# A change to a kernel

A Trainium2 kernel in raw Bass. Each change is traced through the code before it is run; then its result is given, and at the end why.

## The inputs

From the reference program:

~~~python
D_MODEL = 1024
BATCH = 1
SEQ = 512
DEPTH = 1
DEC_BATCH = 1
DEC_SEQ = 1024
PAST_LEN = 128
HEAD_DIM = 64
H_A = 8
KV_A = 2
G_A = H_A // KV_A
H_B = 8
KV_B = 2
G_B = H_B // KV_B
D_A = H_A * HEAD_DIM
D_B = H_B * HEAD_DIM
D_MIX = D_A + D_B
IN_COLS = (H_A + 2 * KV_A + H_B + 2 * KV_B) * HEAD_DIM
WINDOW = 128
BLOCK = 128
KSPAN = BLOCK + 2 * WINDOW
NUM_BUCKETS = 32
MAX_DISTANCE = 128
GRID_W = 64
ROPE_THETA = 10000.0
AX_PAIRS = HEAD_DIM // 4
N_EXPERTS = 16
CAPACITY_FACTOR = 2
D_EXPERT = 512
D_PLE = 256
EPS = 1e-6
NEG = -1e30
kernel_name = "hymba_hybrid_encoder_ec_moe"
_drawn_inputs = setup_inputs
def setup_inputs(seed: int = 0) -> dict:
    key = jax.random.key(seed)
    ks = jax.random.split(key, 24)
    f = jnp.float32
    def nrm(k, shape, scale):
        return jax.random.normal(k, shape, f) * scale
    def gain(k, shape):
        return 1.0 + 0.02 * jax.random.normal(k, shape, f)
    return {
        "x_prompt": nrm(ks[0], (BATCH, SEQ, D_MODEL), 1.0),
        "x_sample": nrm(ks[1], (DEC_BATCH, DEC_SEQ, D_MODEL), 1.0),
        "p_prompt": nrm(ks[2], (DEPTH, BATCH, SEQ, D_PLE), 1.0),
        "p_sample": nrm(ks[3], (DEPTH, DEC_BATCH, DEC_SEQ, D_PLE), 1.0),
        "g_attn": gain(ks[4], (DEPTH, D_MODEL)),
        "w_in": nrm(ks[5], (DEPTH, D_MODEL, IN_COLS), D_MODEL ** -0.5),
        "sink_a": nrm(ks[6], (DEPTH, H_A), 0.5),
        "rel_bias": nrm(ks[7], (NUM_BUCKETS, H_A), 0.5),
        "gq_b": gain(ks[8], (DEPTH, HEAD_DIM)),
        "gk_b": gain(ks[9], (DEPTH, HEAD_DIM)),
        "g_out_a": gain(ks[10], (DEPTH, D_A)),
        "g_out_b": gain(ks[11], (DEPTH, D_B)),
        "w_out": nrm(ks[12], (DEPTH, D_MIX, D_MODEL), D_MIX ** -0.5),
        "g_ffn": gain(ks[13], (DEPTH, D_MODEL)),
        "w_router": nrm(ks[14], (DEPTH, D_MODEL, N_EXPERTS), D_MODEL ** -0.5),
        "w_gate": nrm(ks[15], (DEPTH, N_EXPERTS, D_MODEL, D_EXPERT), D_MODEL ** -0.5),
        "w_up": nrm(ks[16], (DEPTH, N_EXPERTS, D_MODEL, D_EXPERT), D_MODEL ** -0.5),
        "w_down": nrm(ks[17], (DEPTH, N_EXPERTS, D_EXPERT, D_MODEL), D_EXPERT ** -0.5),
        "g_ple": gain(ks[18], (DEPTH, D_MODEL)),
        "w_ple_gate": nrm(ks[19], (DEPTH, D_MODEL, D_MODEL), D_MODEL ** -0.5),
        "w_ple_proj": nrm(ks[20], (DEPTH, D_PLE, D_MODEL), D_PLE ** -0.5),
        "g_final": gain(ks[21], (D_MODEL,)),
    }
def setup_inputs(seed=0):
    import zlib
    import numpy as np
    out = dict(_drawn_inputs(seed))
    spreads = {}
    factors = {'sink_a': 8.0,
     'gq_b': 4.538,
     'gk_b': 4.208,
     'g_out_a': 4.457,
     'g_out_b': 4.335,
     'g_ffn': 4.518,
     'g_ple': 8.0,
     'g_final': 2.746}
    for name, (base, spread) in spreads.items():
        noise = np.random.default_rng([zlib.crc32(name.encode()), seed]).standard_normal(out[name].shape)
        drawn = base * np.exp(spread * noise) if base else spread * noise
        out[name] = __import__('jax').numpy.asarray(drawn.astype(out[name].dtype))
    for name, factor in factors.items():
        out[name] = (out[name] * factor).astype(out[name].dtype)
    return out
~~~

## The kernel

This version passes the check below. Parts that the changes do not touch are left out, as marked.

~~~python
from contextlib import ExitStack
import numpy as np
import concourse.bass as bass
from concourse import mybir
F32 = mybir.dt.float32
F32R = mybir.dt.float32r
U32 = mybir.dt.uint32
ALU = mybir.AluOpType
ACT = mybir.ActivationFunctionType
AX = mybir.AxisListType
P = 128
T_SAMPLE, T_PROMPT = 1024, 512
TOKENS = T_SAMPLE + T_PROMPT
TILES = TOKENS // P
SAMPLE_TILES = T_SAMPLE // P
D = 1024
KC = D // P
HD = 64
HEADS = 8
KV = 2
GROUP = HEADS // KV
QKV = 2 * (HEADS + 2 * KV) * HD
QK_B = (HEADS + KV) * HD
BANK = 512
# ... lines 25 to 29 left out
EXPERTS = 16
# ... lines 31 to 36 left out
class Arena:
    def __init__(self, nc, ctx, stage, kept=None):
        self.nc, self.ctx, self.stage = nc, ctx, stage
        self.held, self.kept, self.before = [], kept, None
# ... lines 41 to 51 left out
    def sem(self, name):
        self.held.append(self.nc.alloc_semaphore(f"{self.stage}_{name}"))
        return self.held[-1]
# ... lines 55 to 57 left out
        self.kept.before = self
# ... lines 59 to 63 left out
    def sems(self, name, n):
        return [self.sem(f"{name}{i}") for i in range(n)]
# ... lines 66 to 76 left out
class Weights:
    def __init__(self, a, name, chunks, cols, ring, hi=None, lo=None, raw=None):
        self.chunks, self.cols, self.ring = chunks, cols, ring
# ... lines 80 to 82 left out
        self.landed = a.sems(f"{name}_landed", ring)
# ... lines 84 to 90 left out
    def high(self, act, k):
        act.wait_ge(self.landed[k % self.ring], 16 * (k // self.ring + 1))
        act.activation(self.hi[:, k, :], self.raw[:, k % self.ring, :], ACT.Copy).then_inc(self.hi_made, 1)
# ... lines 94 to 131 left out
def project_inputs(nc, kept, unit, x, xT, w_in, g_attn, gqk, rope, rel_bias, hot, outside, qT_d, kT_d, v_d, rel_rows_d, rel_d, ahead):
    RING = 4
    FEED = 3
    ROUNDS = 5
    with ExitStack() as ctx:
        a = Arena(nc, ctx, "proj", kept)
        ident, ident_r = unit.f32, unit.r
        sb, sem, sems = a.sb, a.sem, a.sems
# ... lines 140 to 145 left out
        w_hi = sb("w_hi", [P, KC, QKV], F32R)
        w_lo = sb("w_lo", [P, KC, QKV], F32R)
        g_col = sb("g_col", [P, KC])
        gqk_s = sb("gqk_s", [P, 2, HD])
        nhalf = sb("nhalf", [P, HEADS + KV])
        by, plus = sb("by", [P, 3]), sb("plus", [P, 3])
# ... lines 152 to 167 left out
        p_out = a.ps("p_out", [P, 2, QKV])
        p_qk = a.ps("p_qk", [P, 2, 4, P])
        gqk_all = sb("gqk_all", [P, 2, HD])
        bias = BiasRows(a, p_qk[0:HEADS, 0].rearrange("p a c -> p (a c)"))
        w_raw = sb("w_raw", [P, RING, QKV])
        w_landed = sems("w_landed", RING)
# ... lines 174 to 180 stand in the diff
            sem(n) for n in ("squared", "scaled", "meaned", "rooted", "head_meaned"))
        h_hi_made, h_lo_made, mm_done = sem("h_hi_made"), sem("h_lo_made"), sem("mm_done")
        act_step, dve_step, rinvh_made = sem("act_step"), sem("dve_step"), sem("rinvh_made")
# ... lines 184 to 198 left out
        def qa(s):
            return p_out[:, s, 2 * BANK:QKV]
# ... lines 201 to 203 left out
        def _(sp):
            def load_w(k):
                if k >= RING:
                    sp.wait_ge(w_lo_made, k - RING + 1)
                sp.dma_start(w_raw[:, k % RING, :], w_in[k * P:(k + 1) * P, :]).then_inc(w_landed[k % RING], 16)
            def load_xT(t, s):
# ... lines 210 to 213 left out
                rows = slice(row, row + P) if isinstance(t, int) else bass.ds(row, P)
                sp.dma_start(xT_sb[:, s].rearrange("p k q -> p (k q)"), xT[rows, :]).then_inc(xT_landed[s], 16)
            def load_x(t, s):
# ... lines 217 to 220 left out
                rows = slice(row, row + P) if isinstance(t, int) else bass.ds(row, P)
# ... lines 222 to 235 left out
                ahead.store_keys(sp, kT[:].bitcast(F32), bass.ds(row, P))
            def load_first_xT(ks, landed):
                cols = slice(ks.start * P, ks.stop * P)
# ... lines 239 to 246 stand in the diff
            load_xT(1, 1)
            bias.load(sp, rel_bias, hot, outside)
            load_w(3)
            load_x(0, 0)
            load_w(4)
            load_w(5)
            load_x(1, 1)
            load_w(6)
            load_w(7)
# ... lines 256 to 266 left out
            with sp.Fori(1, TILES // 2 - 1) as i:
# ... lines 268 to 280 left out
        def _(pool):
            unit.make(pool)
            pool.memset(nhalf[:], -0.5).then_inc(pool_consts, 1)
            for n, (scale, add) in enumerate(((1.0, EPS), (SCALE ** -2, EPS * SCALE ** -2), (EPS, EPS * EPS))):
                pool.memset(by[:, n:n + 1], scale).then_inc(pool_consts, 1)
                pool.memset(plus[:, n:n + 1], add).then_inc(pool_consts, 1)
            pool.wait_ge(pool_consts, 7)
            def root(t, s):
                pool.wait_ge(squared, t + 1)
                pool.tensor_tensor(mean[:, s, :], ss[:, s, :].broadcast_to([P, 3]), by[:], ALU.mult).then_inc(scaled, 1)
# ... lines 291 to 306 left out
            pool.tensor_scalar(gqk_s[:, 0, :], gqk_all[:, 0, :], SCALE, 0.0, ALU.mult, ALU.add).then_inc(consts, 1)
            pool.tensor_scalar(gqk_s[:, 1, :], gqk_all[:, 1, :], 1.0, 0.0, ALU.mult, ALU.add).then_inc(consts, 1)
            root_heads(0, 0)
            root_heads(1, 1)
            with pool.Fori(1, TILES // 2) as i:
# ... lines 312 to 315 left out
        def _(act):
            def high(t, s):
# ... lines 318 to 320 left out
                act.activation(h_hi[:, s, :, :], xT_sb[:, s], ACT.Copy).then_inc(h_hi_made, 1)
            def square(t, s):
# ... lines 323 to 325 left out
                if not isinstance(t, int) or t >= 2:
                    act.wait_ge(scaled, t - 1)
                act.activation(sq[:], x_sb[:, s, :], ACT.Square, scale=D ** -0.5, accum_out=ss[:, s, :]).then_inc(squared, 1)
# ... lines 329 to 340 stand in the diff
                act.wait_ge(rooted, t + 1)
                if not isinstance(t, int) or t >= 2:
                    act.wait_ge(v_stored[s], (t - s) * 8)
                act.activation(v_sb[:, s, :], vba(s), ACT.Copy, scale=rinv[:, s, 0:1]).then_inc(act_step, 1)
            def post(t, s):
# ... lines 346 to 348 left out
                act.activation(k_hl[:, 0:KV, 0, :], ka(s).rearrange("p (h d) -> p h d", d=HD), ACT.Copy,
                               scale=rinv[:, s, 0:1]).then_inc(act_step, 1)
                act.wait_ge(mm_done, t * 3 + 3)
                act.activation(q_hl[:, 0:HEADS, 0, :], qa(s).rearrange("p (h d) -> p h d", d=HD), ACT.Copy,
                               scale=rinv[:, s, 1:2]).then_inc(act_step, 1)
                act.wait_ge(dve_step, t * V_STEPS + V_ROT)
                act.activation(q_hl[:, HEADS:, 0, :], qg[:, 0:BANK].rearrange("p (h d) -> p h d", d=HD),
                               ACT.Copy).then_inc(act_step, 1)
                act.activation(k_hl[:, KV:, 0, :], qg[:, BANK:].rearrange("p (h d) -> p h d", d=HD),
                               ACT.Copy).then_inc(act_step, 1)
            def copy_out(t, s):
                for r in range(ROUNDS):
# ... lines 361 to 364 left out
                        act.wait_ge(k_stored, t * 64)
                    out = qT[:, 4 * r:4 * r + 4, :] if r < 4 else kT[:]
                    act.activation(out, p_qk[:, (s + r) % 2, :, :], ACT.Copy).then_inc(qk_copied, 1)
# ... lines 368 to 381 stand in the diff
            bias.spread(act, rel_rows_d, rel_d)
            post_middle(0, 0)
            post(0, 0)
# ... lines 385 to 395 left out
            with act.Fori(1, TILES // 2 - 1) as i:
# ... lines 397 to 401 left out
        def _(dve):
# ... lines 403 to 405 left out
                                  ALU.subtract).then_inc(h_lo_made, 1)
            def low_w(k):
                dve.wait_ge(w_hi_made, k + 1)
# ... lines 409 to 420 stand in the diff
                    return t * V_STEPS + n
                def heads(ap, n):
                    return ap.rearrange("p (h d) -> p h d", h=n)
# ... lines 424 to 428 left out
                dve.tensor_tensor(heads(qn[:], HEADS + KV), heads(qkb(s), HEADS + KV),
                                  rinvh[:].unsqueeze(2).broadcast_to([P, HEADS + KV, HD]),
                                  ALU.mult).then_inc(dve_step, 1)
# ... lines 432 to 434 left out
                dve.tensor_tensor(heads(qg[:, 0:BANK], HEADS), heads(qn[:, 0:BANK], HEADS),
                                  gqk_s[:, 0:1, :].broadcast_to([P, HEADS, HD]), ALU.mult)
                dve.tensor_tensor(heads(qg[:, BANK:], KV), heads(qn[:, BANK:], KV),
                                  gqk_s[:, 1:2, :].broadcast_to([P, KV, HD]), ALU.mult).then_inc(dve_step, 1)
# ... lines 439 to 442 left out
                dve.tensor_tensor(heads(qn[:], n), heads(qg[:], n),
                                  cs[:, bass.ds(t, 1), 0:HD].broadcast_to([P, n, HD]), ALU.mult).then_inc(dve_step, 1)
                sin = cs[:, bass.ds(t, 1), HD:].rearrange("p a (j e) -> p a j e", e=2)
                for odd in range(2):
                    dve.tensor_tensor(pairs(rot[:], n, odd), pairs(qg[:], n, 1 - odd),
                                      sin[:, :, :, odd].broadcast_to([P, n, HD // 2]),
                                      ALU.mult).then_inc(dve_step, 1)
# ... lines 450 to 452 left out
                dve.scalar_tensor_tensor(out=k_hl[:, 0:KV, 1, :], in0=heads(ka(s), KV), scalar=rinv[:, s, 0:1],
                                         in1=k_hl[:, 0:KV, 0, :].bitcast(F32), op0=ALU.mult,
                                         op1=ALU.subtract).then_inc(dve_step, 1)
                dve.wait_ge(act_step, t * A_STEPS + A_Q_HI)
                dve.scalar_tensor_tensor(out=q_hl[:, 0:HEADS, 1, :], in0=heads(qa(s), HEADS), scalar=rinv[:, s, 1:2],
                                         in1=q_hl[:, 0:HEADS, 0, :].bitcast(F32), op0=ALU.mult,
# ... lines 459 to 465 left out
            def low_first(made, ks, out):
                dve.wait_ge(made, 1)
                dve.tensor_tensor(h_lo[:, 0, ks, :], xT_sb[:, 0, ks], h_hi[:, 0, ks, :].bitcast(F32),
# ... lines 469 to 483 stand in the diff
            def step(t, s, last=False):
                if not last:
                    low(t + 1, 1 - s)
                post(t, s)
            with dve.Fori(1, TILES // 2 - 1) as i:
# ... lines 489 to 493 left out
        def _(pe):
            PASSES = ((h_hi, w_hi), (h_hi, w_lo), (h_lo, w_hi))
            def chunk(s, c, first, last, after=None):
                cols = slice(c * BANK, (c + 1) * BANK)
# ... lines 498 to 504 left out
                    mm.then_inc(mm_done, 1)
            def first_products():
                pe.wait_ge(first_lo_made, 1)
# ... lines 508 to 517 stand in the diff
                        bias.look_up(pe)
                    fed = k - 2
                    if 0 <= fed < FEED:
                        if fed == 0:
                            pe.wait_ge(h_lo_made, 2)
                        for c in range(QKV // BANK):
                            chunk(1, c, fed, fed + 1)
                for c in range(QKV // BANK):
# ... lines 526 to 569 left out
class AttentionAhead:
    def __init__(self, nc, held, rel_d, sink, g_mix, qT_d, kT_d, v_d):
# ... lines 572 to 587 left out
        self.q_stored, self.k_stored, self.v_stored = (
            held.sem("q_stored"), held.sem("k_stored"), held.sems("v_stored", 2))
# ... lines 590 to 650 left out
def attend(nc, kept, unit, qT_d, kT_d, v_d, ahead, mixed_d, w_next, out_w, ring, ring_low, following):
    with ExitStack() as ctx:
        a = Arena(nc, ctx, "attend", kept)
        ident, ident_r = unit.f32, unit.r
        sb, sem, sems = a.sb, a.sem, a.sems
# ... lines 656 to 661 left out
        T, N, FIRST_PROMPT = T_SAMPLE, TILES, SAMPLE_TILES
# ... lines 663 to 685 left out
        p_t = a.ps("p_t", [P, 2, 4, P])
# ... lines 687 to 690 left out
        late_turned, late_copied = sem("late_turned"), sems("late_copied", 2)
        next_turned, next_hi, next_lo = sem("next_turned"), sem("next_hi"), sem("next_lo")
        nsink_made = sem("nsink_made")
        kb_landed = sems("kb_landed", KV)
        q_landed, w_landed = sems("q_landed", 2), sems("w_landed", 2)
# ... lines 696 to 699 left out
        t_done = sem("t_done")
        t_out = sems("t_out", 2)
# ... lines 702 to 712 left out
        z_made, e_made, den_made, share_made = sem("z_made"), sem("e_made"), sem("den_made"), sems("share_made", 2)
# ... lines 714 to 721 left out
                eng.wait_ge(late_turned, r + 1)
                copy(late_qT[:, 4 * r:4 * r + 4, :] if r < 4 else late_kT[:], (p_o, p_ot)[bank][:]).then_inc(late_copied[bank], 1)
        SPLIT_ORDER = (5, 6, 7, 0, 1, 2, 3, 4)
# ... lines 725 to 731 stand in the diff
        def edges(first, last):
            return (1 if first else 0), (2 if last else 3)
        def is_start(i):
# ... lines 735 to 739 left out
        def run(engine, tile):
            with engine.Fori(0, (SAMPLE_TILES - 2) // 2) as m:
# ... lines 742 to 744 left out
            for i in range(FIRST_PROMPT, N):
                tile(prompt, i, i % 2, i == FIRST_PROMPT, i == N - 1)
        @block.sync
        def _(sp):
            def load(i, s, first, last):
# ... lines 750 to 752 left out
                src = lambda at, size: slice(at, at + size) if isinstance(i, int) else bass.ds(at, size)
# ... lines 754 to 760 left out
                sp.dma_start(ka[s][:, :, lo * P:hi * P].bitcast(F32),
                             kT_d[:, 0:2 * KV, src(start, (hi - lo) * P)]).then_inc(w_landed[s], 16)
# ... lines 763 to 831 left out
        def _(pe):
            def scores(part, i, s, head, first, last):
# ... lines 834 to 838 left out
                elif head == 0:
                    pe.wait_ge(q_landed[s], (i - s) * 8 + 16 * s)
                    pe.wait_ge(w_landed[s], (i - s) * 16 + 32 * s)
# ... lines 842 to 861 left out
            def turn(part, i, head, first, last):
                pe.wait_ge(exp_done, i * 16 + head + 1)
                lo, hi = edges(first, last) if head < HEADS else (0, 4)
                for r in range(part.rounds(head)):
                    n = part.round_of(head, r)
                    if not (is_start(i) and n < 2):
                        pe.wait_ge(t_out[n % 2], part.half(i) + n // 2)
# ... lines 869 to 871 left out
                    last_mm.then_inc(t_done, 1)
# ... lines 873 to 885 left out
            def values_b(part, i, j):
                if j == 3:
                    for b in range(2):
                        pe.wait_ge(t_out[b], part.half(i + 1))
# ... lines 890 to 904 left out
            def tile(part, i, s, first, last):
                start = is_start(i)
                for j in range(2 * HEADS):
# ... lines 908 to 919 left out
                    if HEADS + 3 <= j < HEADS + 6:
# ... lines 921 to 923 left out
                        if j == HEADS + 3:
                            for b in range(2):
                                pe.wait_ge(t_out[b], part.half(i) + HEADS // 2)
# ... lines 927 to 944 left out
            def product_next():
                w_hi, w_lo = w.hi, w.lo
# ... lines 947 to 965 left out
        def copy_turned(eng, bank, part, i, head, first, last, copy):
            kv, g = head % HEADS // GROUP, head % GROUP
            for r in range(part.rounds(head)):
# ... lines 969 to 971 left out
                eng.wait_ge(t_done, part.ago(i) + n + 1)
                if head < HEADS:
# ... lines 974 to 976 left out
                    copy(pT_a[:, lo:hi, kv, g, :], p_t[:, bank, lo:hi, :]).then_inc(t_out[bank], 1)
                else:
                    if head < HEADS + 2 and not is_start(i):
                        eng.wait_ge(pv_done[B], i)
                    copy(pT_b[:, 4 * r:4 * r + 4, kv, g, :], p_t[:, bank, :, :]).then_inc(t_out[bank], 1)
# ... lines 982 to 992 left out
        def _(act):
            def copy(out, in_):
                return act.activation(out, in_, ACT.Copy)
            def exponentials(part, i, s, head, first, last):
                lo, hi = edges(first, last)
                act.wait_ge(ntop_done, i * 16 + head + 1)
                if head >= 4:
                    act.wait_ge(t_done, part.ago(i) + part.round_of(head - 4) + part.rounds(head - 4))
                elif not is_start(i):
                    old = ahead_of(part, first)
                    act.wait_ge(t_done, old.ago(i) - (old.per_tile - old.round_of(head + 12) - old.rounds(head + 12)))
# ... lines 1004 to 1038 left out
            def high_next(t):
# ... lines 1040 to 1042 left out
                act.activation(following.m_hi[:, t, :, :], next_mT, ACT.Copy).then_inc(next_hi, 1)
# ... lines 1044 to 1051 left out
        def _(dve):
# ... lines 1053 to 1073 left out
            def rows(i, g):
                dve.wait_ge(o_turned[g], i + 1)
                dve.wait_ge(share_made[g], i + 1)
                dve.tensor_tensor(o[g][:].rearrange("p (k g) d -> p g k d", k=KV),
                                  p_ot[:].rearrange("p g (k d) -> p g k d", k=KV),
                                  share[g][:].rearrange("p (k g) -> p g k", k=KV).unsqueeze(3)
                                  .broadcast_to([P, GROUP, KV, HD]), ALU.mult).then_inc(o_made[g], 1)
# ... lines 1081 to 1084 left out
            def normalise(i, g):
                dve.wait_ge(rooted[g], i + 1)
                dve.wait_ge(stored[g], i * 16 + 16)
                dve.scalar_tensor_tensor(out=mixed[g][:], in0=o[g][:].rearrange("p h d -> p (h d)"),
                                         scalar=rinv[g][:], in1=g_all[:, g, :], op0=ALU.mult,
                                         op1=ALU.mult).then_inc(mixed_made[g], 1)
# ... lines 1091 to 1181 left out
class ExpertsStart:
    SPLIT = 3
    def __init__(self, nc, kept, ctx, ring, raw_landed, expert_rows, ident_r, late, inputs_low):
        a = Arena(nc, ctx, "edge", kept)
        low = nc.sbuf_base
        S = 2 * T_SAMPLE // EXPERTS
        self.w_hi, self.w_lo = (a.sb(n, [P, self.SPLIT, FC, BANK], F32R) for n in ("w_hi", "w_lo"))
# ... lines 1189 to 1191 left out
        self.p_t = a.ps("p_t", [P, 2, BANK])
        self.hi_made, self.lo_made, self.t_done, self.t_out, self.x_hi_made, self.ple_out = (
            kept.sem(n) for n in ("hi_made", "lo_made", "t_done", "t_out", "x_hi_made", "ple_out"))
# ... lines 1195 to 1222 left out
def mix_and_route(nc, kept, open_block, start, unit, inputs, out_w, ring, g_ffn, w_router, pT, w_pp, acc_d, h_d, ple_d, gates, slots,
# ... lines 1224 to 1229 left out
    with ExitStack() as ctx:
        a = Arena(nc, ctx, "mix", kept)
        ident, ident_r = unit.f32, unit.r
        sb, sem, sems = a.sb, a.sem, a.sems
        w_hi, w_lo = out_parts(out_w)
# ... lines 1235 to 1385 left out
        def _(act):
# ... lines 1387 to 1415 left out
            def split_p(t):
# ... lines 1417 to 1420 left out
                act.activation(pT_hi[:, t % AHEAD], pT_sb[:, t], ACT.Copy).then_inc(pT_hi_made, 1)
            def out_p(t):
# ... lines 1423 to 1426 left out
                act.activation(ple[:, t % AHEAD, :], p_big[:, s, :], ACT.Copy).then_inc(ple_out, 1)
# ... lines 1428 to 1455 left out
        def _(dve):
# ... lines 1457 to 1473 left out
            def norm(t, s):
# ... lines 1475 to 1479 left out
                dve.scalar_tensor_tensor(out=h_sb[:, s, :], in0=x1[:, s, :], scalar=rinv[:, s, :], in1=g_all[:],
                                         op0=ALU.mult, op1=ALU.mult).then_inc(h_made, 1)
# ... lines 1482 to 1484 left out
            def affinity(t):
# ... lines 1486 to 1490 left out
                dve.tensor_scalar(aff[:], e_r[:], share[:], None, ALU.mult).then_inc(aff_made, 1)
# ... lines 1492 to 1535 left out
            def merge(group, col, apart, at_least):
# ... lines 1537 to 1548 left out
                dve.tensor_tensor(delta[:], delta[:], first_wins[:], ALU.mult).then_inc(merged, 1)
# ... lines 1550 to 1712 left out
class TailInputs:
    X = 4
    def __init__(self, kept, ring, ring_r):
# ... lines 1716 to 1718 left out
        self.x_landed, self.g_landed = kept.sems("tail_x_landed", self.X), kept.sem("g_ple_landed")
# ... lines 1720 to 1726 left out
        for cols, landed in ((slice(0, BANK), self.first_landed), (slice(BANK, D), self.x_landed[0])):
            sp.dma_start(self.x[:, 0, cols], acc_d[0:P, cols]).then_inc(landed, 16)
def experts(nc, kept, block, start, unit, h_d, acc_d, w_gate, w_up, w_down, gates, slots, ring, raw_landed, expert_rows, w_pg, pg_hi, pg_lo, pg_raw,
            g_ple, following, ple_stored):
    S, R = 2 * T_SAMPLE // EXPERTS, 2 * T_PROMPT // EXPERTS
    E = EXPERTS
    SPLIT, PER = start.SPLIT, 6
    UNITS = PER * E
    X_ROUNDS, H_ROUNDS = 3, 2
    ROUNDS = X_ROUNDS + H_ROUNDS
    with ExitStack() as ctx:
        a = Arena(nc, ctx, "moe", kept)
        ident, ident_r = unit.f32, unit.r
        sb, sem = a.sb, a.sem
# ... lines 1741 to 1743 left out
        w_hi, w_lo, xT_hi, xT_lo, p_t = start.w_hi, start.w_lo, start.xT_hi, start.xT_lo, start.p_t
        xT_r, called = sb("xT_r", [P, KC, R]), sb("called", [P, 1])
# ... lines 1746 to 1753 left out
        hi_made, lo_made, t_done, t_out, x_hi_made = (
# ... lines 1755 to 1764 left out
        def is_int(e):
            return isinstance(e, int)
        def first_unit(e):
            return 0 if is_int(e) and e == 0 else e * PER - 2
        def first_pair(e):
            return 0 if is_int(e) and e == 0 else e * (PER // 2) - 1
        def units(e):
            if is_int(e) and e == 0:
                return [(j, j, j) for j in range(4)]
            if is_int(e) and e == E:
                return [(4, UNITS - 2, 4), (5, UNITS - 1, 5)]
            return [(j, e * PER - 2 + j, 4 + j) for j in range(PER)]
        def inside(e):
            return not is_int(e) or 0 <= e < E
        def later(e, n):
            return not is_int(e) or e >= n
        def x_round(e):
            return 0 if is_int(e) and e == 0 else e * ROUNDS - H_ROUNDS
        def h_round(e):
            return (E - 1) * ROUNDS + X_ROUNDS if is_int(e) and e == E - 1 else e * ROUNDS + 2 * X_ROUNDS
        def down_done(e):
            return UNITS - 1 if is_int(e) and e == E - 1 else e * PER + PER + 3
        def is_last(e):
# ... lines 1788 to 1800 stand in the diff
            def step(e):
                for j, n, at in units(e):
                    if is_int(n) and n < RAW:
                        continue
                    src = expert_unit(w_gate, w_up, w_down, e if is_int(e) else sp.snap(e), j)
                    sp.wait_ge(pair_done, (n - RAW) // 2 + 1 if is_int(n) else
                               first_pair(e) + j // 2 - RAW // 2 + 1)
# ... lines 1808 to 1814 stand in the diff
            for done in ple_stored:
                sp.wait_ge(done, 16 * TILES // len(ple_stored))
# ... lines 1817 to 1823 stand in the diff
            sp.wait_ge(ys_added, 16 * E)
            following.load_first(sp, acc_d)
            sp.wait_ge(following.x_landed[0], 16)
# ... lines 1827 to 1829 left out
        def _(pool):
            def gather(e):
                pool.wait_ge(t_done, x_round(e - 1) + X_ROUNDS)
                expert_rows.gather_sample(pool, e)
                expert_rows.gather_prompt(pool, e)
            def scatter(e, half):
                y, added, rows, col = ((ys, ys_added, S, e), (yr, yr_added, R, PROMPT_ROW + e))[half]
                if e == E - 1:
# ... lines 1838 to 1846 left out
            for e in range(E - 2):
                if e + 3 < E:
# ... lines 1849 to 1862 left out
        def _(act):
            def split_pg(k):
                act.wait_ge(pg_landed, 32)
                act.wait_ge(following.g_landed, 16)
                act.activation(pg_hi[:, k, :], pg_raw[:, k, :], ACT.Copy, scale=following.g[:, k:k + 1]).then_inc(
                    pg_hi_made, 1)
            def split(e, t):
# ... lines 1870 to 1875 left out
                act.activation(w_hi[:, at % SPLIT], raw[:, at % RAW], ACT.Copy).then_inc(hi_made, 1)
            def x_high(e):
                for r in range(2):
                    act.wait_ge(t_done, x_round(e) + r + 1)
                    act.activation(xT_hi[:, 4 * r:4 * r + 4, :], p_t[:, r, :].rearrange("p (k c) -> p k c", c=S),
                                   ACT.Copy).then_inc(x_hi_made, 1)
# ... lines 1882 to 1886 left out
            def silu_prompt(e):
# ... lines 1888 to 1890 left out
                act.activation(silu_r[R:2 * R, :], p_gu[0:R, :], ACT.Silu).then_inc(silu_made, 1)
            def hidden_high(e):
                act.wait_ge(t_done, h_round(e) + 1)
                act.activation(hidden_parts(e)[0][:], p_t[:, 1, :].rearrange("p (f c) -> p f c", c=S), ACT.Copy).then_inc(
                    h_hi_made, 1)
            def hidden_prompt(e):
# ... lines 1897 to 1902 stand in the diff
                    act.activation(called[:], ident[:, 0:1], ACT.Silu)
                split(e, 4)
                for k in PG_OF.get(e, ()) if is_int(e) else ():
# ... lines 1906 to 1908 left out
                if is_int(e) and e == 0:
                    x_high(1)
                split(e, 6)
                if is_last(e):
                    split(e, 7)
                    hidden_high(e)
                    silu_prompt(e)
# ... lines 1916 to 1922 stand in the diff
                    split(e, 8)
                hidden_high(e)
            split(0, 2)
            over_steps(act, step)
            step(E - 1)
        @block.vector
        def _(dve):
            def split_pg(k):
                dve.wait_ge(pg_hi_made, k + 1)
                dve.scalar_tensor_tensor(out=pg_lo[:, k, :], in0=pg_raw[:, k, :], scalar=following.g[:, k:k + 1],
                                         in1=pg_hi[:, k, :].bitcast(F32), op0=ALU.mult, op1=ALU.subtract).then_inc(
                                             pg_lo_made, 1)
            def split(e, t):
# ... lines 1936 to 1939 left out
                dve.tensor_tensor(w_lo[:, at % SPLIT], raw[:, at % RAW], w_hi[:, at % SPLIT].bitcast(F32),
                                  ALU.subtract).then_inc(lo_made, 1)
            def x_low(e):
                for r in range(2):
                    dve.wait_ge(x_hi_made, e * 2 + r + 1)
                    dve.tensor_tensor(xT_lo[:, 4 * r:4 * r + 4, :], p_t[:, r, :].rearrange("p (k c) -> p k c", c=S),
                                      xT_hi[:, 4 * r:4 * r + 4, :].bitcast(F32), ALU.subtract).then_inc(t_out, 1)
            def x_prompt(e):
                dve.wait_ge(t_done, x_round(e) + X_ROUNDS)
                dve.tensor_copy(xT_r[:], p_t[:, 0, :].rearrange("p (k c) -> p k c", c=R)).then_inc(t_out, 1)
            def multiply_sample(e):
                dve.wait_ge(silu_made, e * 2 + 1)
                dve.wait_ge(unit_done, first_unit(e) + 4)
                dve.tensor_tensor(hid_s[:], p_u[:], silu_s[:], ALU.mult).then_inc(mul_made, 1)
            def multiply_prompt(e):
                dve.wait_ge(silu_made, e * 2 + 2)
                dve.tensor_tensor(hid_r[:], p_gu[R:2 * R, :], silu_r[R:2 * R, :], ALU.mult).then_inc(mul_made, 1)
            def hidden_low_sample(e):
                hi, lo = hidden_parts(e)
                dve.wait_ge(h_hi_made, e + 1)
                dve.tensor_tensor(lo[:], p_t[:, 1, :].rearrange("p (f c) -> p f c", c=S), hi[:].bitcast(F32),
                                  ALU.subtract).then_inc(t_out, 1)
            def hidden_prompt(e):
                dve.wait_ge(t_done, h_round(e) + 2)
                dve.tensor_copy(hT_r[:], p_t[:, 0, 0:FC * R].rearrange("p (f c) -> p f c", c=R)).then_inc(t_out, 1)
            def weigh(e, q):
                if q < 2:
                    dve.wait_ge(unit_done, down_done(e) + q)
                    y, added, rows, src, col = ys, ys_added, slice(0, S), p_y[:, q, :], 0
                else:
                    dve.wait_ge(pair_done, e * 3 + 5 if not is_int(e) or e < E - 1 else UNITS // 2)
                    y, added, rows, col = yr, yr_added, slice((q - 2) * R, (q - 1) * R), PROMPT_ROW
# ... lines 1972 to 1974 left out
                elif q % 2 == 0 and later(e, 1):
                    dve.wait_ge(added, e * 16)
                gate = gates[rows, col + e:col + e + 1] if is_int(e) else gates[rows, bass.ds(e + col, 1)]
                dve.tensor_scalar(y[:, q % 2 * BANK:(q % 2 + 1) * BANK], src, gate, None, ALU.mult).then_inc(weighed, 1)
            def step(e):
                split(e, 3)
                split(e, 4)
                for k in PG_OF.get(e, ()) if is_int(e) else ():
                    split_pg(k)
                split(e, 5)
                multiply_sample(e)
# ... lines 1986 to 1992 stand in the diff
                    return
                split(e, 6)
                multiply_prompt(e)
                x_low(e + 1)
                if inside(e - 1):
                    split(e, 7)
                    weigh(e - 1, 0)
                    x_prompt(e + 1)
# ... lines 2001 to 2006 left out
            def last_step():
                e = E - 1
                split(e, 3)
                split(e, 4)
                for k in PG_OF[e]:
# ... lines 2012 to 2032 left out
        def _(pe):
            def turn_x(e):
                pe.wait_ge(xs_landed, e * 16 + 16)
                if later(e, 1):
                    pe.wait_ge(t_out, x_round(e))
                pe.sem_inc(pe_turn, 1)
                for r in range(2):
# ... lines 2040 to 2042 left out
                    mm.then_inc(t_done, 1)
            def turn_x_prompt(e):
                pe.wait_ge(xr_landed, e * 16 + 16)
                pe.wait_ge(t_out, x_round(e) + 1)
# ... lines 2047 to 2050 left out
                mm.then_inc(t_done, 1)
            def turn_hidden_sample(e):
                pe.wait_ge(mul_made, e * 2 + 1)
                pe.wait_ge(t_out, h_round(e) - 1)
# ... lines 2055 to 2058 left out
                mm.then_inc(t_done, 1)
            def turn_hidden_prompt(e):
                pe.wait_ge(mul_made, e * 2 + 2)
                pe.wait_ge(t_out, h_round(e))
# ... lines 2063 to 2066 left out
                mm.then_inc(t_done, 1)
# ... lines 2068 to 2084 left out
            def gate_up(e, half):
                if half == 0:
                    pe.wait_ge(t_out, x_round(e) + X_ROUNDS - 1)
# ... lines 2088 to 2094 left out
            def gate_up_prompt(e, half):
                at = units(e)[2 * half][2]
                if half == 0:
                    pe.wait_ge(t_out, x_round(e) + X_ROUNDS)
# ... lines 2099 to 2103 left out
            def down(e, j):
                pe.wait_ge(t_out, h_round(e) + (1 if is_last(e) else H_ROUNDS))
# ... lines 2106 to 2110 left out
            def down_prompt(e):
                at = units(e + 1)[-2][2]
                if is_last(e):
                    pe.wait_ge(t_out, h_round(e) + H_ROUNDS)
# ... lines 2115 to 2154 left out
def embed_out(nc, kept, block, start, unit, acc_d, ple_d, w_hi, w_lo, inputs, g_final, y):
    X = inputs.X
    with ExitStack() as ctx:
# ... lines 2158 to 2160 left out
        sb, sem, sems = under.sb, a.sem, a.sems
# ... lines 2162 to 2170 left out
        x_landed, e_landed = inputs.x_landed, sems("e_landed", 2)
        IN, OUT = 0, 1
        squared, meaned, rooted = sems("squared", 2), sems("meaned", 2), sems("rooted", 2)
# ... lines 2174 to 2176 left out
        y_stored, first_turned = sems("y_stored", 2), sem("first_turned")
# ... lines 2178 to 2242 left out
        def _(act):
# ... lines 2244 to 2253 left out
            def high(t):
# ... lines 2255 to 2257 left out
                for n, k in enumerate(parts(t)):
# ... lines 2259 to 2262 left out
                    act.activation(h_hi[:, s, k, :], p_T[:, k, :], ACT.Copy).then_inc(hi_made, 1)
            def sigmoid(t):
# ... lines 2265 to 2268 left out
                act.activation(gate[:], p_out[:, t % 2, :], ACT.Sigmoid,
                               scale=rinv[:, IN, t % 2:t % 2 + 1]).then_inc(gated, 1)
# ... lines 2271 to 2289 left out
            def last():
# ... lines 2291 to 2294 left out
                for h in range(2):
                    cols = slice(h * BANK, (h + 1) * BANK)
                    act.wait_ge(mm_done, 2 * t + 1 + h)
                    act.activation(gate[:, cols], p_out[:, t % 2, cols], ACT.Sigmoid,
                                   scale=rinv[:, IN, t % 2:t % 2 + 1]).then_inc(half_gated, 1)
# ... lines 2300 to 2312 left out
                act.activation(y_sb[:, t % 2, BANK:], gate[:, BANK:], ACT.Copy,
                               scale=rinv[:, OUT, t % 2:t % 2 + 1]).then_inc(half_y_made, 1)
# ... lines 2315 to 2318 left out
        def _(dve):
# ... lines 2320 to 2325 left out
            def out(t):
# ... lines 2327 to 2332 left out
                dve.tensor_tensor(x3[:], gate[:], e_sb[:, s, :], ALU.mult).then_inc(scaled, 1)
                dve.wait_ge(scaled, t + 1)
                dve.tensor_tensor(x3[:], x3[:], x_sb[:, t % X, :], ALU.add).then_inc(x3_made, 1)
            def final(t):
# ... lines 2337 to 2342 left out
                dve.scalar_tensor_tensor(out=y_sb[:, s, :], in0=x3[:], scalar=rinv[:, OUT, s:s + 1], in1=gf_all[:],
                                         op0=ALU.mult, op1=ALU.mult).then_inc(y_made, 1)
            def last():
# ... lines 2346 to 2349 left out
                for h in range(2):
                    cols = slice(h * BANK, (h + 1) * BANK)
                    dve.wait_ge(half_gated, h + 1)
                    dve.tensor_tensor(x3[:, cols], gate[:, cols], e_sb[:, t % 2, cols], ALU.mult).then_inc(half_scaled, 1)
# ... lines 2354 to 2359 left out
                    dve.tensor_tensor(gate[:, cols], x3[:, cols], gf_all[:, cols], ALU.mult).then_inc(half_gained, 1)
# ... lines 2361 to 2367 left out
                dve.scalar_tensor_tensor(out=half_v[:], in0=half_v[:], scalar=half_y[:], in1=half_y[:], op0=ALU.mult,
                                         op1=ALU.mult).then_inc(half_newton, 1)
# ... lines 2370 to 2524 left out
~~~

## The check

Each version is built for the chip and then run in the instruction-level simulator with its race detector on. The run must end, and the outputs must be finite and agree with the reference within bounds. A version can fail by a data race, a semaphore race, a deadlock, NaN or inf, wrong values, a read of memory that it has not written, or a refusal by the build. The simulator fills memory that was never written with NaN and refuses most reads of bytes that still belong to an earlier tile.

## Change 1, to the kernel above

~~~diff
--- before.py
+++ after.py
@@ -174,7 +174,8 @@
         gqk_landed = sem("gqk_landed")
         g_landed, consts = sem("g_landed"), sem("consts")
         w_hi_made, w_lo_made = sem("w_hi_made"), sem("w_lo_made")
-        block_hi_made, block_lo_made = sem("block_hi_made"), sem("block_lo_made")
+        BLOCKS, BY_BLOCKS = QKV // BANK, 3
+        block_hi_made, block_lo_made, block_landed = sem("block_hi_made"), sem("block_lo_made"), sems("block_landed", BLOCKS - 1)
         first_xT_landed, first_hi_made, first_lo_made = sem("first_xT_landed"), sem("first_hi_made"), sem("first_lo_made")
         xT_landed, x_landed, cs_landed = sems("xT_landed", 2), sems("x_landed", 2), sem("cs_landed")
         squared, scaled, meaned, rooted, head_meaned = (
@@ -239,8 +240,11 @@
                 sp.dma_start(xT_sb[:, 0].rearrange("p k q -> p (k q)")[:, cols], xT[0:P, cols]).then_inc(landed, 16)
             load_first_xT(slice(0, KC // 2), first_xT_landed)
             sp.dma_start(g_col[:], g_attn).then_inc(g_landed, 16)
-            load_w(0)
-            sp.wait_ge(first_xT_landed, 16)
+            for c in range(BLOCKS):
+                cols = slice(c * BANK, (c + 1) * BANK)
+                sp.dma_start(w_raw[:, 0, cols], w_in[0:P, cols]).then_inc(
+                    w_landed[0] if c == BLOCKS - 1 else block_landed[c], 16)
+            sp.wait_ge(block_landed[0], 16)
             load_w(1)
             load_w(2)
             load_first_xT(slice(KC // 2, KC), xT_landed[0])
@@ -329,12 +333,15 @@
             def high_w(k):
                 act.wait_ge(w_landed[k % RING], 16 * (k // RING + 1))
                 act.activation(w_hi[:, k, :], w_raw[:, k % RING, :], ACT.Copy, scale=g_col[:, k:k + 1]).then_inc(w_hi_made, 1)
-            def high_first_w():
-                act.wait_ge(w_landed[0], 16)
-                for c in range(QKV // BANK):
-                    cols = slice(c * BANK, (c + 1) * BANK)
-                    act.activation(w_hi[:, 0, cols], w_raw[:, 0, cols], ACT.Copy, scale=g_col[:, 0:1]).then_inc(
-                        w_hi_made if c == QKV // BANK - 1 else block_hi_made, 1)
+            def high_blocks(k):
+                for c in range(BLOCKS):
+                    cols, last = slice(c * BANK, (c + 1) * BANK), c == BLOCKS - 1
+                    if k == 0 and not last:
+                        act.wait_ge(block_landed[c], 16)
+                    else:
+                        act.wait_ge(w_landed[k], 16)
+                    act.activation(w_hi[:, k, cols], w_raw[:, k, cols], ACT.Copy, scale=g_col[:, k:k + 1]).then_inc(
+                        w_hi_made if last else block_hi_made, 1)
             def post_middle(t, s):
                 act.wait_ge(mm_done, t * 3 + 2)
                 act.activation(sqh[:], qkb(s), ACT.Square, scale=HD ** -0.5).then_inc(act_step, 1)
@@ -368,14 +375,16 @@
             act.wait_ge(first_xT_landed, 16)
             act.activation(h_hi[:, 0, 0:KC // 2, :], xT_sb[:, 0, 0:KC // 2], ACT.Copy).then_inc(first_hi_made, 1)
             act.wait_ge(g_landed, 16)
-            high_first_w()
+            high_blocks(0)
             for k in range(1, KC):
                 if k == 3:
                     act.wait_ge(xT_landed[0], 16)
                     act.activation(h_hi[:, 0, KC // 2:, :], xT_sb[:, 0, KC // 2:], ACT.Copy).then_inc(h_hi_made, 1)
-                if k == 3:
                     high(1, 1)
-                high_w(k)
+                if k < BY_BLOCKS:
+                    high_blocks(k)
+                else:
+                    high_w(k)
             bias.store(act, rel_rows_d)
             square(0, 0)
             square(1, 1)
@@ -409,12 +418,12 @@
                 dve.scalar_tensor_tensor(out=w_lo[:, k, :], in0=w_raw[:, k % RING, :], scalar=g_col[:, k:k + 1],
                                          in1=w_hi[:, k, :].bitcast(F32), op0=ALU.mult,
                                          op1=ALU.subtract).then_inc(w_lo_made, 1)
-            def low_first_w():
-                for c in range(QKV // BANK):
-                    cols, last = slice(c * BANK, (c + 1) * BANK), c == QKV // BANK - 1
-                    dve.wait_ge(w_hi_made if last else block_hi_made, 1 if last else c + 1)
-                    dve.scalar_tensor_tensor(out=w_lo[:, 0, cols], in0=w_raw[:, 0, cols], scalar=g_col[:, 0:1],
-                                             in1=w_hi[:, 0, cols].bitcast(F32), op0=ALU.mult,
+            def low_blocks(k):
+                for c in range(BLOCKS):
+                    cols, last = slice(c * BANK, (c + 1) * BANK), c == BLOCKS - 1
+                    dve.wait_ge(*((w_hi_made, k + 1) if last else (block_hi_made, k * (BLOCKS - 1) + c + 1)))
+                    dve.scalar_tensor_tensor(out=w_lo[:, k, cols], in0=w_raw[:, k, cols], scalar=g_col[:, k:k + 1],
+                                             in1=w_hi[:, k, cols].bitcast(F32), op0=ALU.mult,
                                              op1=ALU.subtract).then_inc(w_lo_made if last else block_lo_made, 1)
             def post(t, s):
                 def done(n):
@@ -469,15 +478,17 @@
                                   ALU.subtract).then_inc(out, 1)
             low_first(first_hi_made, slice(0, KC // 2), first_lo_made)
             dve.wait_ge(g_landed, 16)
-            low_first_w()
+            low_blocks(0)
             for k in range(1, KC):
                 if k == 3:
                     low_first(h_hi_made, slice(KC // 2, KC), h_lo_made)
-                if k == 3:
                     low(1, 1)
                 if k == 5:
                     bias.add(dve)
-                low_w(k)
+                if k < BY_BLOCKS:
+                    low_blocks(k)
+                else:
+                    low_w(k)
             post(0, 0)
             low(2, 0)
             post(1, 1)
@@ -508,10 +519,10 @@
                 for k in range(KC):
                     if k == KC // 2:
                         pe.wait_ge(h_lo_made, 1)
-                    for c in range(QKV // BANK):
-                        if k == 0 and c < QKV // BANK - 1:
-                            pe.wait_ge(block_lo_made, c + 1)
-                        elif k == 0 or c == 0:
+                    for c in range(BLOCKS):
+                        if k < BY_BLOCKS and c < BLOCKS - 1:
+                            pe.wait_ge(block_lo_made, k * (BLOCKS - 1) + c + 1)
+                        elif k < BY_BLOCKS or c == 0:
                             pe.wait_ge(w_lo_made, k + 1)
                         chunk(0, c, k, k + 1)
                     if k == 3:
@@ -725,7 +736,7 @@
         next_mT = p_s[:, 0, :].rearrange("p (k q) -> p k q", k=KC)
         def split_next(part, i, j):
             for tile, steps, chunks in ((FIRST_PROMPT - 1, (4, 5, 6), (5, 6, 7)), (FIRST_PROMPT, (4, 6, 8, 10), (0, 1, 2, 3)),
-                                        (FIRST_PROMPT + 1, (12,), (4,))):
+                                        (FIRST_PROMPT + 1, (4,), (4,))):
                 if isinstance(i, int) and i == tile and j in steps:
                     chunk = chunks[steps.index(j)]
                     part(chunk, SPLIT_ORDER.index(chunk))
@@ -1788,13 +1799,13 @@
             return is_int(e) and e == E - 1
         def hidden_parts(e):
             return (last_hT_hi, last_hT_lo) if is_last(e) else (hT_hi, hT_lo)
-        PG_OF = {2: range(0, 5), E - 1: range(5, KC)}
+        PG_OF = {3: range(0, 5), E - 1: range(5, KC)}
         def scatter_at(e, half):
             return 4 * (E - 2) + 4 * half + 2 * (e - E + 2) + 2 if e >= E - 2 else 4 * e + 2 * half + 2
         def over_steps(engine, step):
-            for e in (0, 1, 2):
+            for e in range(4):
                 step(e)
-            with engine.Fori(3, E - 1) as e:
+            with engine.Fori(4, E - 1) as e:
                 step(e)
         @block.sync
         def _(sp):
@@ -1808,7 +1819,7 @@
                     sp.sem_inc(sp_turn, 1)
                     sp.dma_start(raw[:, at % RAW], src).then_inc(raw_landed[at % RAW], 16)
             following.load_gain(sp, g_ple)
-            for e in (0, 1):
+            for e in range(3):
                 step(e)
             sp.wait_ge(start.ple_out, TILES)
             sp.wait_ge(t_out, 2)
@@ -1817,7 +1828,7 @@
             for half in range(2):
                 sp.dma_start(pg_raw[:, 4 * half:4 * half + 4, :],
                              w_pg.rearrange("(k p) c -> p k c", p=P)[:, 4 * half:4 * half + 4, :]).then_inc(pg_landed, 16)
-            with sp.Fori(2, E) as e:
+            with sp.Fori(3, E) as e:
                 step(e)
             step(E)
             sp.wait_ge(pair_done, 3 * E - 2)
@@ -1897,6 +1908,9 @@
                 act.wait_ge(t_done, h_round(e) + 2)
                 act.activation(xT_r[:, 0:FC, :], p_t[:, 0, 0:FC * R].rearrange("p (f c) -> p f c", c=R), ACT.Copy).then_inc(
                     t_out, 1)
+            def x_prompt_second():
+                act.wait_ge(t_done, x_round(1) + X_ROUNDS)
+                act.activation(xT_r[:], p_t[:, 0, :].rearrange("p (k c) -> p k c", c=R), ACT.Copy).then_inc(t_out, 1)
             def step(e):
                 split(e, 3)
                 if is_int(e) and e == 0:
@@ -1916,7 +1930,9 @@
                     hidden_prompt(e)
                     return
                 silu_prompt(e)
-                if not is_int(e) or e:
+                if is_int(e) and e == 0:
+                    x_prompt_second()
+                else:
                     x_high(e + 1)
                 if inside(e - 1):
                     split(e, 7)
@@ -1986,7 +2002,6 @@
                 if is_int(e) and e == 0:
                     x_low(1)
                     multiply_prompt(0)
-                    x_prompt(1)
                     hidden_low_sample(0)
                     hidden_prompt(0)
                     split(0, 6)
~~~

### Trace

1. The hunks, in order:
 - `project_inputs` names: `BLOCKS = 1536 // 512 = 3`, `BY_BLOCKS = 3`, and two new semaphores `block_landed[0..1]`.
 - SP: chunk 0 of `w_in` arrives in three DMAs; the wait moves from `first_xT_landed` to `block_landed[0]`.
 - ACT: `high_blocks(k)` for k = 0, 1, 2 writes `w_hi` in thirds.
 - DVE: `low_blocks(k)` does the same for `w_lo`.
 - PE: waits per block for k < 3.
 - `split_next`: chunk 4 moves from step 12 to step 4 of tile 9.
 - `PG_OF` moves from step 2 to 3; `over_steps` unrolls 0..3, then runs `Fori(4, E - 1)`.
 - SP of `experts`: unrolls 0..2, then `Fori(3, E)`.
 - ACT gains `x_prompt_second`, which writes `xT_r`, reads `p_t[:, 0]` and increments `t_out`. DVE loses `x_prompt(1)` in step 0.

2. Chunk 0 loads. The three DMAs write `w_raw[:, 0, 0:512]`, `512:1024` and `1024:1536`, each with a full increment of 16 on its own semaphore. Does the count of `w_landed[0]` still fit? The last block gives 16, and `load_w(4)` brings 32, where `high_w(4)` waits `16 * (4 // 4 + 1)` = 32. Can `load_w(4)` overtake the wait for 16? It waits `w_lo_made` >= 1, which comes after DVE's wait on `w_hi_made` >= 1, itself after ACT's `wait_ge(w_landed[0], 16)`. Closed. `first_xT_landed` is still waited on by ACT before it reads the first half of `xT_sb`.

3. Block counters. For k = 0, `block_hi_made` reaches 1, 2 and `w_hi_made` 1. For k = 1: 3, 4 and 2. For k = 2: 5, 6 and 3. DVE waits `k * 2 + c + 1`: 1, 2, then 3, 4, then 5, 6. PE waits the same numbers on `block_lo_made` and `w_lo_made` `k + 1` at c = 2. For k >= 3 PE waits `w_lo_made` at c = 0. In `high_blocks(1)` and `high_blocks(2)`, `w_landed[k]` >= 16 covers the whole row, and k < RING makes `w_raw[:, k]` the right slot. `load_w(5)` waits `w_lo_made` >= 2, after every block of k = 1. These close.

4. The interleave at k = 2: PE waits `h_lo_made` >= 2, produced by `low(1, 1)` on DVE before `low_w(3)`. DVE needs `high(1, 1)`, which ACT issues at k = 3 before `high_w(3)`. Neither needs PE's chunk 3, so no cycle arises.

5. `split_next`: with i = 9 and j = 4, `part(4, 7)` runs eight steps sooner, still eighth in `SPLIT_ORDER`. Whether SP has issued chunk 4's load before something that tile 9 must provide is in omitted lines. This stays undecided, with no printed fault.

6. Unrolling. For int e = 3 the units are n = 16..21 with `at` = 4..9; for SPLIT = 3, 16 % 3 = 1 = 4 % 3. `Fori(4, 15)` runs 4..14, then the separate last step is 15. No expert is lost. SP step 2 as int: n = 10 waits `(10 - RAW) // 2 + 1`; the other formula gives `5 - RAW // 2 + 1`, the same for even RAW. Closed.

7. The pg load. SP now issues units up to 15, then pg, then 16..21. ACT at step 3 splits two units and then waits `pg_landed` >= 32. Could that hold SP up? `t=3` in step 3 is about unit 19, issued by SP after the pg DMAs. Thus pg has been issued once that split has data. DVE follows `pg_hi_made`, k + 1 in order: 0..4, then 5..7. No cycle.

8. The moved copy: first its memory. `xT_r` is read by PE for expert 0's prompt products. ACT writes it after `silu_prompt(0)`, which reads `p_gu`. DVE's `multiply_prompt(0)` reads the other half of `p_gu` with only `silu_made` >= 2, so silu follows the finished prompt product. The write over old `xT_r` is ordered. The read of `p_t[:, 0]` follows `t_done` >= `x_round(1) + 3` = 6. ACT may read PSUM and write SBUF.

9. Next, the count of `t_out`. Expert 0's x rounds give 1, 2, 3. `x_low(1)` gives 4 and 5 from DVE, the prompt copy 6, `hidden_low_sample(0)` 7, `hidden_prompt(0)` 8. Before the change every one of 4..8 came from DVE in program order. Now the sixth comes from ACT.
 - Can 7 overtake ACT's increment? `hidden_low_sample(0)` waits `h_hi_made` >= 1, which ACT issues in `hidden_high(0)` after `x_prompt_second`; ACT is strict FIFO, by the Trainium skill's TensorE page. Closed.
 - Can ACT's increment overtake 5? ACT waits `t_done` >= 6. The sixth turn is `turn_x_prompt(1)`, whose wait is `t_out` >= `x_round(1) + 1` = 4. That orders only the first half of `x_low(1)`. The second half, r = 1, waits `x_hi_made` >= 4 and then reads `p_t[:, 1]` on DVE. ACT made `x_hi_made` 4 itself but never waits for DVE's consumption. Nothing printed in ACT's path waits for the r = 1 subtraction.

10. Who waits for 5? `turn_hidden_sample(0)` has `pe.wait_ge(t_out, h_round(e) - 1)` = 5, meant to show that `p_t[:, 1]` is free. Its other wait, `mul_made` >= 1, is met by `multiply_sample(0)`, which DVE issues before `x_low(1)`. With `t_out` at 4 and ACT's copy finished, the count becomes 5 while DVE still reads bank 1. PE can then pass and write that bank. `gate_up(1, 0)` waits `x_round(1) + 2` = 5 too, for `xT_lo`.

11. Could something else order it? `turn_hidden_prompt(0)` waits `mul_made` >= 2, which follows `x_low(1)`, and needs 6, so it is safe; but `t_done` 7 precedes 8, so it comes after `turn_hidden_sample(0)`. ACT's copy could only be too late to satisfy the 5 if PE issued expert 0's last prompt product after `turn_hidden_sample(0)`. PE's step order is omitted. The printed waits alone leave 5 reachable by either DVE's second `x_low` increment or ACT's copy.

12. Weighing. The projection blocks close on their counters, and the unrolling keeps its counts. The risk is `x_prompt_second` sharing `t_out` with DVE's r = 1 increment: the wait for 5 can be met by different increments. The bank 1 overwrite is its consequence, and the semaphore ambiguity is met first. The omitted PE order leaves some room for a pass. The forecast is a semaphore race.

Verdict before the run: it fails with a semaphore race (chance of passing: 35 in 100).

### Result

The version failed with a semaphore race.

~~~text
SemaphoreRace: Activation (I-7686) increments semaphore 136:kept_t_out from 5 to 6 and is not ordered after PE (I-8308)'s wait for it >= 5, which can be met by DVE (I-7921) (incremented it to 5) and also by this update: on hardware the wait may pass after either.
~~~

## Trying a fix

Steps 9 and 10 found this: Activation's increment of `kept_t_out` from 5 to 6 is `x_prompt_second`, DVE's to 5 is the end of `x_low(1)`, and PE's wait for 5 can count either. ACT must wait for DVE's 5 itself, which keeps the moved copy.

~~~diff
--- before.py
+++ after.py
@@ -1910,4 +1910,5 @@
                     t_out, 1)
             def x_prompt_second():
+                act.wait_ge(t_out, x_round(1) + X_ROUNDS - 1)
                 act.wait_ge(t_done, x_round(1) + X_ROUNDS)
                 act.activation(xT_r[:], p_t[:, 0, :].rearrange("p (k c) -> p k c", c=R), ACT.Copy).then_inc(t_out, 1)
~~~

The new wait is for 3 + 3 - 1 = 5, so ACT's increment follows all five that PE's wait counts. No cycle is printed: `x_low(1)` needs `x_high(1)`, which ACT issues earlier. DVE's seventh increment still follows ACT's sixth through `h_hi_made`. What remains is a fault behind this one, in the later pg split, the unrolled step 3 or the omitted PE order; the earlier stages probably ran cleanly. A pass is likely. Chance of passing: 87 in 100.

The patched version passed the check.

The pass confirms that ordering ACT's increment after the counts up to 5 removes the reported race, and that no other fault in this version fails the check; it was not run on a chip. The patch cures the fault and keeps the copy on ACT. It gives up only the overlap of that copy with DVE's second `x_low(1)` subtraction. The forecast's remaining risks, the later pg split and the unrolled step 3, did not show.

## Why change 1 failed

The rule behind the message: an increment that a wait does not count, but by which the wait can also be met, must be ordered after that wait or after the increments that the wait counts. One DVE queue making them in order protected the old lines.

On a chip (not run), if ACT's copy supplies the fifth count, PE may write `p_t[:, 1]` while DVE still reads it, which the Trainium skill's PSUM page calls a collision error. It needs a late DVE subtraction.

The trace in hindsight. Steps 9 and 10 decided it, and both hold. Step 11's doubt about PE's omitted order is settled for the wait that the message reports, though the message does not say which of the two printed waits for 5 that is. Step 5 was left open on omitted lines, and step 7's "about unit 19" rests on the unprinted body of `split`. The patched version keeps both of those edits and passes, which settles them for the simulator. In the patched version the bank 1 overwrite of steps 10 and 12 can no longer come about through ACT's copy.

To carry over. When one increment of a counting semaphore moves to another engine, take every wait for a lower count and check that the moved increment is ordered after that wait, or after the increments that the wait was meant to count. Check the later increments in the same way against every wait that counts the moved one, as step 9 did for the seventh.
